# A change to a kernel

A Trainium2 kernel in Tile. Each change is traced through the code before it is run; then its result is given, and at the end why.

## The inputs

From the reference program:

~~~python
D_MODEL = 1024
BATCH = 1
SEQ = 1024
DEPTH = 2
CTX_LEN = 256
GRID_W = 64
D_MIX = D_MODEL
D_SSD = D_MIX // 2
SSD_HEAD_DIM = 64
SSD_HEADS = D_SSD // SSD_HEAD_DIM
SSD_GROUPS = 2
SSD_HPG = SSD_HEADS // SSD_GROUPS
SSD_STATE = 128
SSD_CONV = 3
SSD_CHUNK = 128
D_S5 = D_MIX - D_SSD
S5_CH = 16
S5_GROUPS = D_S5 // S5_CH
S5_STATE = 64
FFN_CONV = 3
D_FF = 2816
XBC_DIM = D_SSD + 2 * SSD_GROUPS * SSD_STATE
D_PROJ = D_SSD + XBC_DIM + 2 * SSD_HEADS + D_S5
NORM_EPS = 1e-6
kernel_name = 'hybrid_bidir_ssd_s5_flow_block'
~~~

The reference program's inputs, by name, type and shape:

~~~text
x: float32 [1, 1024, 1024]
c: float32 [1, 1024]
ctx: float32 [1, 256, 1024]
c_ctx: float32 [1024]
w_ada: float32 [2, 1024, 6144]
b_ada: float32 [2, 6144]
g_pre_mix: float32 [2, 1024]
g_post_mix: float32 [2, 1024]
g_pre_ffn: float32 [2, 1024]
g_post_ffn: float32 [2, 1024]
w_in: float32 [2, 1024, 2064]
ssd_conv_w: float32 [2, 3, 1024]
ssd_conv_b: float32 [2, 1024]
ssd_dt_bias: float32 [2, 2, 8]
ssd_a_log: float32 [2, 2, 8]
ssd_d: float32 [2, 8]
ssd_norm_g: float32 [2, 512]
s5_a_re: float32 [2, 2, 32, 64]
s5_a_im: float32 [2, 2, 32, 64]
s5_log_dt: float32 [2, 2, 32]
s5_b_re: float32 [2, 32, 64, 16]
s5_b_im: float32 [2, 32, 64, 16]
s5_c_re: float32 [2, 32, 16, 64]
s5_c_im: float32 [2, 32, 16, 64]
s5_d: float32 [2, 512]
s5_glu_w: float32 [2, 512, 512]
s5_glu_b: float32 [2, 512]
w_out: float32 [2, 1024, 1024]
ffn_w_up: float32 [2, 1024, 5632]
ffn_conv_w: float32 [2, 3, 5632]
ffn_conv_b: float32 [2, 5632]
ffn_w_down: float32 [2, 2816, 1024]
~~~

## The kernel

This version passes the check below. Parts that the changes do not touch are left out, as marked.

~~~python
import math
from contextlib import ExitStack
import concourse.bass as bass
import concourse.tile as tile
from concourse import mybir
from concourse._compat import with_exitstack
F32 = mybir.dt.float32
F32R = mybir.dt.float32r
I32 = mybir.dt.int32
AF = mybir.ActivationFunctionType
OP = mybir.AluOpType
AX = mybir.AxisListType
P = 128
D = 1024
KT = D // P
SEQ = 1024
CTX = 256
TOK = SEQ + CTX
DEPTH = 2
NCH = TOK // P
NG = 32
GP = 16
NS = 64
CH = 16
T8 = 8
GAP = 2
CA = TOK // 8 + GAP
EPS = 1e-6
MAGIC = 12582912.0
HB = 640
# ... lines 31 to 47 left out
class Kern:
# ... lines 49 to 52 left out
        self.bg, self.fg, self.late, self.flags, self.fgn, self.ytb = [], [], [], set(), 1, 2
    def pools(self):
        tc, ctx = self.tc, self.ctx
        self.const = ctx.enter_context(tc.tile_pool(name="const", bufs=1))
        self.par = ctx.enter_context(tc.tile_pool(name="par", bufs=2))
# ... lines 58 to 62 left out
        self.dram = ctx.enter_context(tc.tile_pool(name="dram", bufs=1, space=bass.MemoryType.DRAM))
    def pool(self, name, bufs=1, **kw):
        return self.tc.tile_pool(name=name, bufs=bufs, reuse_waits="tile", **kw)
    def tick(self, n=1):
        for _ in range(n):
            late, self.late = self.late, []
            for k, f in late:
                if k:
                    self.late.append((k - 1, f))
                else:
                    f()
            for _ in range(self.fgn):
                while self.fg and next(self.fg[0], StopIteration) is StopIteration:
                    self.fg.pop(0)
            while self.bg:
                it = self.bg.pop(0)
                if next(it, StopIteration) is not StopIteration:
                    self.bg.append(it)
                    break
    def defer(self, k, f):
        self.late.append((k, f))
# ... lines 84 to 87 left out
    def order(self, later, first):
        self.tc.add_manual_dep(later.ins, first.ins.name,
                               mybir.DependencyInfo(mybir.DependencyClass.NoSync, mybir.DependencyReason.DATA),
                               reason="order of a queue")
    def flag(self, name, it):
        self.flags.add(name)
        def run():
            yield from it
            self.flags.discard(name)
        return run()
    def psum(self, name="ps"):
        return self.pss.tile([P, 512], F32, name=name, tag="ps")
    def consts(self):
# ... lines 101 to 103 left out
        self.ident = c.tile([P, P], F32, name="ident")
        nc.vector.tensor_scalar(self.ident, jp, 0.0, None, op0=OP.is_equal)
# ... lines 106 to 112 left out
        self.eye16 = c.tile([P, CH], F32, name="eye16")
        nc.vector.tensor_reduce(self.eye16, self.ident.rearrange("p (b c) -> p c b", c=CH), axis=AX.X, op=OP.add)
        self.sel = c.tile([P, 32], F32, name="sel")
        nc.vector.tensor_reduce(self.sel, self.ident.rearrange("p (j r) -> p r j", r=32),
# ... lines 117 to 140 left out
    def sincos(self, s, c, x, shape):
# ... lines 142 to 153 left out
        for cc in (c2, c3, rest):
            v.scalar_tensor_tensor(r, k, -cc, r, op0=OP.mult, op1=OP.add)
# ... lines 156 to 178 left out
    def s5_tables(self, l, pool, pa):
        nc, I = self.nc, self.I
        v = nc.vector
        lam = self.par.tile([P, 2, 3, 32], F32, name="lam", bufs=1)
        pw = pool.tile([P, 2, 9, 32], F32, name="pw")
        cN = pool.tile([P, 2, GP, CH], F32, name="cN")
        bb = pool.tile([P, 2, 2, GP, CH], F32, name="bb")
        dcol = pool.tile([P, 4], F32, name="dcol")
        if True:
            if True:
# ... lines 189 to 194 left out
                for j, nm in enumerate(("s5_c_re", "s5_c_im")):
                    self.sp.dma_start(crow[:, j], dap(I[nm], l * NG * CH * NS, [[NS, P], [P * NS, 4], [1, NS]]))
# ... lines 197 to 201 left out
                for j in range(2):
                    v.tensor_tensor(rows[:, 2 + j].rearrange("p (a n) -> p a n", a=2),
                                    rows[:, j].rearrange("p (a n) -> p a n", a=2),
                                    step.unsqueeze(2).to_broadcast([32, 2, NS]), op=OP.mult)
                yield
                ps = self.psum()
                for j in range(4):
                    self.pe.transpose(ps[:, j * 32:(j + 1) * 32], rows[:, j], self.ident[:32, :32])
                nl = pa.tile([P, 4, 32], F32, name="nl")
                v.tensor_copy(nl.rearrange("p a b -> p (a b)"), ps[:, :P])
                for j in range(2):
                    ps = self.psum()
                    for b4 in range(4):
                        for h in range(2):
                            self.pe.matmul(ps[h * NS:(h + 1) * NS, b4 * P:(b4 + 1) * P], crow[:, j, b4], self.ident,
                                             start=True, stop=True, tile_position=(0, h * NS))
                    for h in range(2):
                        pp = slice(h * NS, (h + 1) * NS)
                        nc.scalar.copy(cN[pp, j], ps[pp].rearrange("p (g a c) -> p g a c", a=2, c=CH)[:, :, h])
                ps = self.psum()
                self.pe.transpose(ps[:, :4], drow, self.ident[:4, :4])
                v.tensor_copy(dcol, ps[:, :4])
                brow = pa.tile([P, 2, GP, CH], F32, name="brow", tag="big", bufs=2)
                for j, nm in enumerate(("s5_b_re", "s5_b_im")):
                    self.sp.dma_start(brow[:, j], dap(I[nm], l * NG * NS * CH, [[CH, P], [2 * NS * CH, GP], [1, CH]]))
# ... lines 227 to 236 left out
                t1 = pa.tile([P, 4, 32], F32, name="t1")
                for a, b0, n in ((1, 1, 1), (2, 1, 2), (4, 1, 4)):
                    o = slice(a + b0, a + b0 + n)
                    bs = slice(b0, b0 + n)
                    ar = pw[:, 0, a:a + 1].to_broadcast([P, n, 32])
                    ai = pw[:, 1, a:a + 1].to_broadcast([P, n, 32])
                    self.cmul(v, pw[:, 0, o], pw[:, 1, o], ar, ai, pw[:, 0, bs], pw[:, 1, bs], t1[:, :n])
# ... lines 244 to 251 left out
                self.cmul(v, fr[:, 0], fr[:, 1], nr[:, 0], pw[:, 1, 1], nl[:, 0], nr[:, 3], t1[:, 0])
                v.tensor_tensor(fr, fr, nr[:, 2:3].to_broadcast([P, 2, 32]), op=OP.mult)
                yield
                u1 = pa.tile([P, GP, CH], F32, name="u1")
                for d in range(2):
                    fb = lambda j: fr[:, j, d * GP:(d + 1) * GP].unsqueeze(2).to_broadcast([P, GP, CH])
                    self.cmul(v, bb[:, 0, d], bb[:, 1, d], fb(0), fb(1), brow[:, 0], brow[:, 1], u1)
                sq = pa.tile([P, 2, 32], F32, name="sq")
                l8 = pw[:, 0, 8], pw[:, 1, 8]
                self.cmul(v, sq[:, 0], sq[:, 1], *l8, *l8, t1[:, 0])
                for i, (re, im) in enumerate((l8, (sq[:, 0], sq[:, 1]))):
                    v.tensor_copy(lam[:, i, 0], re)
                    v.tensor_scalar(lam[:, i, 1], im, -1.0, None, op0=OP.mult)
                    v.tensor_copy(lam[:, i, 2], im)
        T = dict(lam=lam, wt=self.dram.tile([P, GP, 2, 2, P], F32, name=f"wt{l}"),
                 ct=self.dram.tile([P, NG, 3 * P], F32, name=f"ct{l}"))
        self.T[l] = T
        return pw, cN, bb, dcol
    def s5_powers(self, par, j, n, rev, dg, G):
        a = par[0][:, j, 0:n, dg:dg + G]
# ... lines 272 to 278 stand in the diff
        def put(w, gs, d):
            ps = self.psum()
# ... lines 281 to 357 stand in the diff
                              dap(kk, (7 - s) * CH, [[240, CH], [240 * CH, NG], [1, P]]))
    def s5_inputs(self, T, X, ut, pool):
        nc = self.nc
        nxt = None
        for i in range(9):
            cur, nxt = nxt, []
            if i < 8:
                U = pool.tile([P, 4, CA], F32, name="U4", bufs=2)
                self.sp.dma_start(U, ut[:, 4 * i:4 * i + 4])
                nxt.append(U)
                for g in (2 * i, 2 * i + 1):
                    W = pool.tile([P, 2, 2, P], F32, name="tabW", bufs=3)
                    self.sp.dma_start(W, T["wt"][:, g])
                    nxt.append(W)
            if i:
                for q in range(2):
                    g = 2 * i - 2 + q
                    for d in range(2):
                        ps = self.psum()
                        pv = ps[:, :2 * CA].rearrange("p (j c) -> p j c", j=2)
                        for j in range(2):
                            for h in range(2):
                                self.pe.matmul(pv[h * NS:(h + 1) * NS, j], cur[1 + q][:, d, j, h * NS:(h + 1) * NS],
                                               cur[0][:, 2 * q + h], start=True, stop=True, tile_position=(0, h * NS))
                        nc.scalar.copy(X[:, :, d * GP + g, 1 - d:1 - d + CA], pv)
                if i % 2 == 0:
                    for d in range(2):
                        self.s5_pairs(T, X, d, i // 2 - 1, False, pool)
            yield
    def s5_pairs(self, T, X, d, m, post, pool):
        v = self.nc.vector
        cs, n = CA + 1, CA // 2
        o = (d * GP + 4 * m) * cs
        a, b = ((0, 1), (2, 1))[d] if post else ((1, 2), (1, 0))[d]
        def col(c, swap=False):
            return bass.AP(tensor=X.tensor, offset=X.offset + o + c + (32 * cs if swap else 0),
                           ap=[list(X.ap[0]), [-32 * cs if swap else 32 * cs, 2], [cs, 4], [2, n]])
        lam = T["lam"][:, 0, :, d * GP + 4 * m:d * GP + 4 * m + 4].unsqueeze(3)
        lm = [lam[:, 0:1].to_broadcast([P, 2, 4, n]), lam[:, 1:3].to_broadcast([P, 2, 4, n])]
        t = pool.tile([P, 2, 4, n], F32, name="sp")
        for j in range(2):
            v.tensor_tensor(t, col(a, j == 1), lm[j], op=OP.mult)
            v.tensor_tensor(col(b), col(b), t, op=OP.add)
    def s5_scan(self, T, X, pool):
        v = self.nc.vector
        cs = CA + 1
        def col(cf, cb, swap=False):
            return bass.AP(tensor=X.tensor, offset=X.offset + cf + (32 * cs if swap else 0),
                           ap=[list(X.ap[0]), [-32 * cs if swap else 32 * cs, 2], [GP * cs + cb - cf, 2], [cs, GP]])
        lam = T["lam"][:, 1].rearrange("p r (d g) -> p r d g", d=2)
        lm = lam[:, 0:1].to_broadcast([P, 2, 2, GP]), lam[:, 1:3]
        nc_ = CTX // T8
        for s in range(CA // 2 - GAP // 2):
            if s == 0:
                continue
            if s < nc_ // 2:
                cf, cb = 2 * s + 2, nc_ - 2 - 2 * s
            else:
                cf = 2 * s + GAP + 2
                cb = CA - 2 - (2 * s - nc_)
            if s == nc_ // 2:
                v.tensor_copy(X[:, :, 0:GP, nc_ + GAP], X[:, :, 0:GP, nc_])
                v.tensor_copy(X[:, :, GP:, CA], X[:, :, GP:, 0])
# ... lines 421 to 427 stand in the diff
            yield
    def s5_save(self, X, xh, d):
        tail = self.sp.tail
        for h in range(2):
            for j in range(2):
                i = self.sp.dma_start(xh[:, h, j * NS:(j + 1) * NS, d].rearrange("g n c -> n g c"),
                                      X[h * NS:(h + 1) * NS, j, d * GP:(d + 1) * GP, d:d + CA])
                self.order(i, tail)
    def s5_out(self, T, ut, xh, yd, pool, c0=0):
        nc = self.nc
        n = CA - c0
        L = {}
        for q in range(GP + 2):
            if q < GP:
                C = self.unit(4 * P, name="tabC").rearrange("p (g d m) -> p g d m", g=2, d=2)
                self.sp.dma_start(C.rearrange("p g d m -> p g (d m)"), T["ct"][:, 2 * q:2 * q + 2, :2 * P])
                if q % 2 == 0:
                    K = self.unit(4 * P, name="tabK").rearrange("p (g m) -> p g m", g=4)
                    self.sp.dma_start(K, T["ct"][:, 2 * q:2 * q + 4, 2 * P:])
                    U = self.unit(4 * CA, name="U4").rearrange("p (g c) -> p g c", c=CA)
                    self.sp.dma_start(U, ut[:, 2 * q:2 * q + 4])
                H = self.unit(4 * CA, name="H").rearrange("p (h d c) -> p h d c", h=2, d=2)
# ... lines 450 to 456 left out
            if q % 4 == 0:
                Y = pool.tile([P, 8, CA], F32, name="Y8")
            r = 2 * (q % 2)
            ps = self.psum()
            pv = ps[:, :2 * CA].rearrange("p (j c) -> p j c", j=2)
# ... lines 462 to 466 left out
            nc.scalar.copy(Y[:, r:r + 2, c0:], pv[:, :, c0:])
            if q % 4 == 3:
                for t in range(T8):
                    self.sp.dma_start(dap(yd, ((q // 4) * P * T8 + t) * CA + c0,
                                          [[T8 * CA, CH], [CH * T8 * CA, 8], [1, n]]),
                                      Y[t * CH:(t + 1) * CH, :, c0:])
            yield
    def params(self, l, q):
        nc, I, par = self.nc, self.I, self.par
        v = nc.vector
        pr = self.prs[l] = {}
        rows = par.tile([P, P], F32, name="rows", tag="rows", bufs=1)
# ... lines 479 to 487 left out
        ps = self.psum()
        self.pe.transpose(ps[:, :r], rows[:r], self.ident[:r, :r])
        cols = par.tile([P, r], F32, name="cols")
# ... lines 491 to 494 left out
        fc = par.tile([P, 4 * nt], F32, name="fcols")
        for i in range(2):
            fr = par.tile([P, P], F32, name="frows", tag="rows", bufs=1)
# ... lines 498 to 504 left out
            ps = self.psum()
            self.pe.transpose(ps[:, :n], fr[:n], self.ident[:n, :n])
# ... lines 507 to 509 left out
        small = par.tile([P, 40], F32, name="small")
# ... lines 511 to 516 left out
        ea = par.tile([P, 16], F32, name="ea")
        self.vexp(ea, small[:, 16:32], (P, 16))
        pr["ea"] = ea
        pr["hglu_b"] = par.tile([P, 4], F32, name="hglu")
        v.tensor_scalar(pr["hglu_b"], pr["s5_glu_b"], 0.5, None, op0=OP.mult)
    def cond(self):
# ... lines 523 to 526 left out
        ps = self.psum()
        self.pe.transpose(ps[:, :16], rows, self.ident[:16, :16])
# ... lines 529 to 532 left out
    def ada(self, l, pr, blocks, tags, ahead, gap=0):
        nc, v = self.nc, self.nc.vector
        if "ada" not in pr:
            pr["ada"] = self.par.tile([P, 48, 2], F32, name="ada")
        w = self.I["w_ada"]
        nb = len(blocks)
        todo = [(i, k2) for i in range(nb) for k2 in range(4)]
        raws, ps = {}, None
        for n in range(len(todo) + ahead):
# ... lines 542 to 547 left out
            if n >= ahead:
                i, k2 = todo[n - ahead]
                raw = raws.pop(n - ahead)
                if ps is None:
                    ps = self.psum()
                for kk in range(2):
                    k = 2 * k2 + kk
                    j = k % 4
                    self.pe.matmul(ps[32 * j:32 * j + 32], self.cv[:, k, 30 - 2 * i:62 - 2 * i], raw[:, kk],
                                   start=i == 0 and k < 4, stop=i == nb - 1 and k >= 4, tile_position=(0, 32 * j))
            for _ in range(1 + gap):
                yield
        sb = self.wp.tile([P, 512], F32, name="adas", tag="adaw", bufs=1)
        nc.scalar.copy(sb, ps)
        yield
        ps = self.psum()
        m = 2 * nb
# ... lines 565 to 567 left out
        v.tensor_tensor(pr["ada"][:, c0:c0 + 4 * nb].rearrange("p (i j) r -> p i j r", j=4),
                        ps[:, :4 * m].rearrange("p (j i r) -> p i j r", j=4, r=2),
                        pr["b_ada"][:, c0:c0 + 4 * nb].rearrange("p (i j) -> p i j", j=4).unsqueeze(3)
                        .to_broadcast([P, nb, 4, 2]), op=OP.add)
    def modvec(self, pr, which):
        v, par = self.nc.vector, self.par
        a = pr["ada"]
        def g(nm):
            return pr[nm].unsqueeze(2).to_broadcast([P, 8, 2])
        if which in ("A1", "A2"):
            s0, gn = (8, "g_pre_mix") if which == "A1" else (32, "g_pre_ffn")
            t = par.tile([P, 8, 2], F32, name=which)
            v.tensor_scalar(t, a[:, s0:s0 + 8], 1.0, None, op0=OP.add)
            v.tensor_tensor(t, t, g(gn), op=OP.mult)
        else:
            s0, gn = (16, "g_post_mix") if which == "G1" else (40, "g_post_ffn")
            t = par.tile([P, 8, 2], F32, name=which)
            v.tensor_tensor(t, a[:, s0:s0 + 8], g(gn), op=OP.mult)
        pr[which] = t
    def split(self, src, nk, n=P, eng=None):
# ... lines 588 to 593 left out
        nc.scalar.copy(hi[:, :m], raw[:, :m])
# ... lines 595 to 607 left out
    def stats(self, xs, n, pool, bufs=3):
# ... lines 609 to 618 left out
        ps = self.psum()
# ... lines 620 to 625 left out
        for j0 in range(0, nt, 4):
            m = min(4, nt - j0)
            ps = self.psum()
            for j in range(m):
                self.pe.matmul(ps[:, j * P:(j + 1) * P], rs[:, j0 + j:j0 + j + 1].to_broadcast([P, P]), self.ident,
                                 start=True, stop=True)
            nc.scalar.copy(R[:, j0 * P:(j0 + m) * P], ps[:, :m * P])
# ... lines 633 to 636 left out
    def prenorm(self, xs, blk, R, A, B, out, pool, eng=None):
        nc, v = self.nc, self.nc.vector
        t0, n, _ = blk
# ... lines 640 to 646 left out
    def split_act(self, t, n, eng=None):
        hi, lo = self.unit(n, F32R, "ahi"), self.unit(n, F32R, "alo")
        self.nc.scalar.copy(hi, t)
        (eng or self.nc.vector).tensor_tensor(lo, t, hi.bitcast(F32), op=OP.subtract)
        return hi, lo
    def postnorm(self, xs, blk, G, pool, save):
        nc, v = self.nc, self.nc.vector
        t0, n, _ = blk
        R = yield from self.stats(xs, n, pool)
        for k in range(KT):
# ... lines 657 to 659 left out
            for sl, r in self.segs(t0, n):
                v.scalar_tensor_tensor(xs[k][:, sl], xs[k][:, sl], G[:, k, r:r + 1], xk[:, sl], op0=OP.mult, op1=OP.add)
# ... lines 662 to 664 left out
    def load_block(self, blk, pool):
        nc = self.nc
        t0, n, _ = blk
        xt = pool.tile([P, KT, HB], F32, name="xt", tag="big", bufs=2)
        for j in range(n // P):
# ... lines 670 to 674 left out
            for h in range(2):
                ps = self.psum()
                for k in range(4):
                    self.pe.transpose(ps[:, k * P:(k + 1) * P], t[:, (4 * h + k) * P:(4 * h + k + 1) * P], self.ident)
                nc.scalar.copy(xt[:, 4 * h:4 * h + 4, j * P:(j + 1) * P], ps.rearrange("p (k t) -> p k t", k=4))
        return [xt[:, k] for k in range(KT)]
    def save_block(self, xs, blk):
        t0, n, _ = blk
        for k in range(KT):
            self.sp.dma_start(self.xd[:, k, t0:t0 + n], xs[k])
    def store_out(self, xs, blk, pool):
        nc = self.nc
        t0, n, _ = blk
        for j in range(n // P):
            for h in range(2):
                ps = self.psum()
                for k in range(4):
                    self.pe.transpose(ps[:, k * P:(k + 1) * P], xs[4 * h + k][:, j * P:(j + 1) * P], self.ident)
                ob = pool.tile([P, 512], F32, name="ob", tag="nt")
                nc.scalar.copy(ob, ps)
# ... lines 695 to 698 left out
    def proj(self, w, H, parts):
        for b, o, n in parts:
# ... lines 701 to 703 left out
            self.tick()
    def proj_first(self, ws, a):
        o = [[(t0, n, self.psm.tile([P, 512], F32, name="mm")[:, :n]) for t0, n in BLK0[0][2]] for _ in ws]
        for k in range(KT):
            for (whi, wlo), pieces in zip(ws, o):
                for t0, n, ps in pieces:
                    self.mm3(ps, (whi[:, k:k + 1], wlo[:, k:k + 1]), a[k:k + 1], slice(t0, t0 + n), k == 0, k == KT - 1)
        def it(pieces):
            for t0, n, ps in pieces:
                yield 0, t0, n, ps
                self.tick()
        return [it(p) for p in o]
# ... lines 716 to 722 stand in the diff
            nc.scalar.copy(ub[:, :, c:c + n // T8], ps.rearrange("p (c t) -> p t c", t=T8))
        def put():
            for g in range(8):
                self.sp.dma_start(dap(ut, (8 * m + g) * CA, [[NG * CA, CH], [CH * NG * CA, T8], [1, CA]]),
                                  ub[g * CH:(g + 1) * CH])
        self.defer(0, put)
    def proj_dt(self, l, H, parts, dtT):
        nc, g = self.nc, self.nc.gpsimd
        raw = self.wp.tile([P, KT, 16], F32, name="rawdt", tag="raw")
        self.sp.dma_start(raw, self.win(l, 1536, 16))
# ... lines 733 to 736 left out
        for d in range(2):
            s = slice(32 * d, 32 * d + 8)
            nc.scalar.copy(dhi[:, :, s], raw[:, :, 8 * d:8 * d + 8])
            g.tensor_tensor(dlo[:, :, s], raw[:, :, 8 * d:8 * d + 8], dhi[:, :, s].bitcast(F32), op=OP.subtract)
        for _, t0, n, ps in self.proj((dhi, dlo), H, parts):
            h = t0 // HB
            nc.scalar.copy(dtT[64 * h:64 * h + 64, t0 - h * HB:t0 - h * HB + n], ps[:64])
    def proj_z(self, l, H, m, w, parts, xbc, pool, tanh=False):
        nc = self.nc
        for _, t0, n, ps in self.proj(w, H, parts):
# ... lines 747 to 754 left out
            self.defer(0, lambda t0=t0, n=n, zb=zb: self.sp.dma_start(xbc[m, :, t0:t0 + n], zb))
            yield
    def conv(self, raw, o, n, i, tok, xbc, pr, pool, pp):
# ... lines 758 to 760 left out
        for a in range(0, n, m):
# ... lines 762 to 765 left out
            for k in (1, 2):
                x = raw[:, b + k:b + k + c]
                if pp:
                    p = pp.tile([P, 384], F32, name="cvp")[:, :c]
# ... lines 770 to 774 left out
            self.defer(1, lambda t=t, a=a, c=c: self.sp.dma_start(xbc[4 + i, :, tok + a:tok + a + c], t))
    def proj_conv(self, l, H, i, parts, xbc, pr, halo, pool, pp, src=None):
# ... lines 777 to 779 left out
        for b in range(2):
# ... lines 781 to 792 left out
            for _, t0, n, ps in src or self.proj(w, H, part):
                p0 = t0 - HB + 2 if b else (1 if t0 < CTX else o + 1 + t0 - CTX)
                nc.scalar.copy(cv[:, p0:p0 + n], ps)
            if b:
                self.conv(cv, 0, HB + 1, i, HB - 1, xbc, pr, pool, pp)
            else:
                if ctx:
                    self.conv(cv, 0, CTX, i, 0, xbc, pr, pool, pp)
                n = HB - CTX
                self.conv(cv, o, n - 1, i, CTX, xbc, pr, pool, pp)
                g.tensor_copy(halo[:, i], cv[:, o + n - 1:o + n + 1])
    def ssd_pre(self, dtT, pr, cumr, keep, pool, S):
        nc, v = self.nc, self.nc.vector
        W = NCH * 16
        pvs = []
        for j0, m in ((0, 3), (3, 2)):
            ps = self.psum()
            for j in range(m):
                self.pe.transpose(ps[:, j * P:(j + 1) * P], dtT[:, (j0 + j) * P:(j0 + j + 1) * P], self.ident)
# ... lines 812 to 814 left out
        v3 = lambda t: t.rearrange("p (c k) -> p c k", k=16)
        x, e, s, t, q = mk("dt_x"), mk("dt_e"), mk("dt_s"), mk("dt_t"), mk("dt_q")
        for c0, m, pv in pvs:
            for d in range(2):
                v.tensor_tensor(v3(x)[:, c0:c0 + m, 8 * d:8 * d + 8], pv[:, :, 32 * d:32 * d + 8],
                                pr["dt_bias"][:, None, 8 * d:8 * d + 8].to_broadcast([P, m, 8]), op=OP.add)
        v.scalar_tensor_tensor(t, x, -1.0, x, op0=OP.mult, op1=OP.min)
        self.vexp(e, t, (P, W), pool)
        v.tensor_scalar(t, e, 2.0, None, op0=OP.add)
        v.reciprocal(s, t)
        v.tensor_tensor(s, s, e, op=OP.mult)
        v.tensor_tensor(q, s, s, op=OP.mult)
        v.tensor_scalar(t, q, 2.0 / 17, None, op0=OP.mult)
        for i in (15, 13, 11, 9, 7, 5, 3):
            v.scalar_tensor_tensor(t, t, 2.0 / i, q, op0=OP.add, op1=OP.mult)
        v.scalar_tensor_tensor(t, t, 2.0, s, op0=OP.add, op1=OP.mult)
# ... lines 831 to 837 stand in the diff
        for d in range(2):
            self.pe.matmul(v3(ps[:, :W])[:, :, 8 * d:8 * d + 8], self.tri[:, d], v3(dA)[:, :, 8 * d:8 * d + 8],
                             start=True, stop=True)
        cum = mk("cum")
        v.tensor_copy(cum, ps[:, :W])
        yield
        ps = self.psum()
        self.pe.matmul(ps[:, :W], self.ones, dA, start=True, stop=True)
        etot = keep.tile([P, W], F32, name="etot")
        te = keep.tile([P, W], F32, name="te")
# ... lines 848 to 855 left out
        ps = self.psum()
        self.pe.transpose(ps[:, :P], cum[:, :P], self.ident)
        self.pe.transpose(ps[:W - P, P:2 * P], cum[:, P:], self.ident)
# ... lines 859 to 861 left out
        g = lambda a: a.rearrange("p (c d h) -> p c d h", c=NCH, d=2)
# ... lines 863 to 866 left out
    def ssd_xe(self, xs, c, d, S, pool):
        xe = pool.tile([P, 8, 64], F32, name="xe", tag="yt", bufs=self.ytb)
        self.nc.gpsimd.tensor_tensor(xe, xs.rearrange("p (h e) -> p h e", h=8),
                                     S["te"][:, c, d].unsqueeze(2).to_broadcast([P, 8, 64]), op=OP.mult)
        return xe
    def ssd_sum(self, bt, xe):
        ps = self.psum()
# ... lines 874 to 877 left out
    def ssd_state(self, cs, S, xbc, dr, pool):
# ... lines 879 to 881 left out
        for t in range(len(cs) + 3):
# ... lines 883 to 887 left out
            if 0 <= t < len(cs):
                c, xb = cs[t], XB.pop(t)
                xt = XT[t] = pool.tile([P, 768], F32, name="xs", bufs=3)
                ps = self.psum()
                for i in range(4):
                    self.pe.transpose(ps[:, i * P:(i + 1) * P], xb[:, i], self.ident)
                nc.scalar.copy(xt[:, :512], ps)
                ps = self.psum()
                for i in range(2):
                    self.pe.transpose(ps[:, i * P:(i + 1) * P], xb[:, 4 + i], self.ident)
                nc.scalar.copy(xt[:, 512:], ps[:, :2 * P])
# ... lines 899 to 901 left out
            if 0 <= t < len(cs):
                c, xt = cs[t], XT.pop(t)
                self.sp.dma_start(dr["xt"][c], xt)
                if c != 2:
                    hb = self.ssd_chain(self.ssd_sum(xt[:, 512:], XE.pop(t)), hb, c, 1, S, pool, "hb")
                    self.defer(1, lambda c=c, hb=hb: self.sp.dma_start(dr["hb"][c], hb))
            yield
    def ssd_chain(self, cur, prev, c, d, S, pool, tag):
# ... lines 910 to 912 left out
        et = S["etot"][:, c, d].unsqueeze(2).to_broadcast([P, 8, 64])
        if prev is None:
            nc.scalar.copy(h, cur)
        elif d:
            t = pool.tile([P, 512], F32, name="hs", tag="yt", bufs=self.ytb)
            nc.scalar.copy(t, cur)
# ... lines 919 to 939 left out
    def ssd_first(self, C, hf, S, xbc, dr, pool):
# ... lines 941 to 943 left out
        if c < NCH - 1:
            hf = self.ssd_chain(self.ssd_sum(xt[:, 512:], self.ssd_xe(xt[:, :512], c, 0, S, pool)), hf, c, 0, S, pool, "hf")
        if "R" in C:
# ... lines 947 to 949 left out
            if c != 1:
                C["hb"] = pool.tile([P, 512], F32, name="hbl", bufs=2)
                self.sp.dma_start(C["hb"], dr["hb"][0 if c == NCH - 1 else c + 1])
            cb = self.psum()
            for g in range(2):
                self.pe.matmul(cb[:, g * P:(g + 1) * P], C["bc"][:, g], C["bc"][:, 2 + g], start=True, stop=True)
# ... lines 956 to 967 left out
        if "R" in C:
            M, E = C["R"]
            v.tensor_tensor(M, M, E, op=OP.add)
            for g in range(2):
                v.tensor_tensor(M[:, 4 * g:4 * g + 4], M[:, 4 * g:4 * g + 4],
                                cb[:, None, g * P:(g + 1) * P].to_broadcast([P, 4, P]), op=OP.mult)
        return hf
    def ssd_second(self, C, pr, yp, pool):
        nc, v = self.nc, self.nc.vector
        M, xs, bc = C["R"][0], C["xt"], C["bc"]
        yd = self.psum()
        for h in range(8):
            o = (h % 2) * 64
            self.pe.matmul(yd[o:o + 64, (h // 2) * P:(h // 2 + 1) * P], xs[:, h * 64:(h + 1) * 64], M[:, h],
                             start=True, stop=True, tile_position=(0, o))
        v4 = lambda a: a.rearrange("p (k t) -> p k t", k=4)
        Y = pool.tile([P, 4, P], F32, name="Y", tag="yt", bufs=self.ytb)
        nc.gpsimd.tensor_tensor(Y, C["xf"], pr["dcol"].unsqueeze(2).to_broadcast([P, 4, P]), op=OP.mult)
        v.tensor_tensor(Y, v4(yd), Y, op=OP.add)
        off = [(hp, ec) for hp, ec in zip((C["hf"], C["hb"]), C["ec"]) if hp is not None]
        for hp, ec in off:
            yo = self.psum()
# ... lines 990 to 994 left out
    def ssd_norm(self, yp, tok, xbc, Y, blks, pr, pool):
# ... lines 996 to 1000 left out
        R = yield from self.stats([yp[:, k] for k in range(4)], 2 * P, pool, 2)
        for b, (t0, n, _) in enumerate(blks):
# ... lines 1003 to 1009 left out
    def s5_gate(self, l, yd, t0, segs, pieces, Y, pr):
        nc, v = self.nc, self.nc.vector
        tot = sum(n for _, n in segs)
        G, GS = [], []
        for k in range(4):
            g = self.unit(tot, name="g5")
            for o, n in segs:
                c0 = (t0 + o) // T8 + (GAP if t0 + o >= CTX else 0)
                self.sp.dma_start(g[:, o:o + n].rearrange("p (t c) -> p t c", t=T8),
                                  yd[k * P:(k + 1) * P, :, c0:c0 + n // T8])
            G.append(g)
        yield
        for k in range(4):
            nc.scalar.activation(G[k], G[k], AF.Gelu_apprx_tanh)
            GS.append(self.split_act(G[k], tot))
        yield
        for m in range(4):
            w = self.split(dap(self.I["s5_glu_w"], l * 512 * 512 + m * P, [[512, P], [P * 512, 4], [1, P]]), 4, eng=nc.gpsimd)
            s = self.unit(tot, name="sg")
            for si, o, n in pieces:
# ... lines 1030 to 1032 left out
                v.scalar_tensor_tensor(s[:, o:o + n], s[:, o:o + n], 1.0, G[m][:, o:o + n], op0=OP.add, op1=OP.mult)
            for o, n in segs:
                nc.scalar.activation(Y[4 + m][:, o:o + n].rearrange("p (c t) -> p c t", t=T8),
                                     s[:, o:o + n].rearrange("p (t c) -> p c t", t=T8), AF.Copy, scale=0.5)
            yield
    def wout(self, l, blk, y, new, mt):
        nc = self.nc
        a = [self.split_act(y[k], blk[1]) for k in range(KT)]
        for m in range(KT):
# ... lines 1042 to 1044 left out
            for o, n in blk[2]:
                ps = self.psm.tile([P, 512], F32, name="mm")[:, :n]
                self.mm3(ps, w, a, slice(o, o + n))
                nc.scalar.copy(out[:, o:o + n], ps)
            yield
    def ffn(self, l, blk, h2, new, pr, pool, ng):
# ... lines 1051 to 1061 left out
        def up_tile(j):
            half = []
            for s in range(2):
# ... lines 1065 to 1080 left out
                self.tick()
# ... lines 1082 to 1084 left out
            nc.scalar.copy(g[:, 0], half[0])
            v.tensor_tensor(g[:, 1], half[0], g[:, 0].bitcast(F32), op=OP.subtract)
            return g[:, 0], g[:, 1]
        G, acc = {}, []
        for gi, grp in enumerate(groups):
            for j in grp:
                if j not in G:
                    G[j] = up_tile(j)
            if gi + 1 < ng:
                j = groups[gi + 1][0]
                G[j] = up_tile(j)
            for m in range(KT):
# ... lines 1097 to 1100 left out
                self.tick()
                for o, c in pieces:
                    ps = self.psm.tile([P, 512], F32, name="mm")[:, :c]
                    self.mm3(ps, w, [G[j] for j in grp], slice(o, o + c))
                    if gi == 0:
                        nc.scalar.copy(acc[m][:, o:o + c], ps)
# ... lines 1107 to 1109 left out
    def mods(self, l, cbs, which, par=False, gap=0):
        if par:
            yield from self.params(l, self.sp)
        yield from self.ada(l, self.prs[l], cbs, ("adaw",), 1, gap)
        for w in which:
            self.modvec(self.prs[l], w)
    def chain(self, l, blk, mt, out, pool):
        pr = self.prs[l]
        yield from self.postnorm(mt, blk, pr["G1"], pool, True)
        R = yield from self.stats(mt, blk[1], pool)
        yield from self.prenorm(mt, blk, R, pr["A2"], pr["ada"][:, 24:32], out, pool)
    def s5_setup(self, l, side, engw, engc):
        pt = self.stack.enter_context(self.pool(f"tp{l}", side=side))
        with self.pool(f"s5a{l}", side=side) as pa:
            tp = yield from self.s5_tables(l, pt, pa)
        with self.pool(f"tab{l}", side=side) as pb:
            yield from self.s5_tabw(l, self.T[l], tp, pb, engw)
            for _ in range(4):
                yield
            yield from self.s5_tabc(l, self.T[l], tp, pb, engc)
    def open_keep(self, l):
        es = ExitStack()
        return es, es.enter_context(self.pool(f"keep{l}", side="right"))
    def layer(self, l, H):
        nc, dr = self.nc, self.dram
        pr = self.prs[l]
# ... lines 1136 to 1138 left out
        yd = dr.tile([512, T8, CA], F32, name=f"yd{l}")
        xh = dr.tile([GP, 2, P, 2, CA], F32, name=f"xh{l}")
        ut = dr.tile([P, NG, CA], F32, name=f"ut{l}")
        xbc = dr.tile([12, P, TOK], F32, name=f"xbc{l}")
        ds = dict(xt=dr.tile([NCH, P, 768], F32, name=f"xt{l}"), hb=dr.tile([NCH, P, 512], F32, name=f"hb{l}"),
                  cum=dr.tile([NCH * 16, P], F32, name=f"cum{l}"))
        p0, p1 = [[(b, o, n) for o, n in BLK0[b][2]] for b in range(2)]
        pz = [(0, CTX, HB - CTX)] + p1 if last else p0 + p1
        halo = self.par.tile([P, 8, 2], F32, name="halo")
        lefts, es = ExitStack(), ExitStack()
        rights, keep = self.open_keep(l) if l else self.keep0
        S = {}
        with self.inp0 if l == 0 else ExitStack() as es0:
            pool = self.pin if l == 0 else es0.enter_context(self.pool(f"in{l}", side="right"))
            conv = lambda i, p, pp=None, src=None: self.proj_conv(l, H, i, p, xbc, pr, halo, pool, pp, src)
            for i in range(4):
                conv(i, p0, None, self.first.pop(0) if l == 0 and i < 2 else None)
            if l:
                while self.fg:
                    self.tick()
                self.flush()
                self.before.close()
                self.fgn = 1
            T = self.T[l]
            dtT = self.unit(HB, name="dtT")
        with self.pool(f"u{l}") as pu:
# ... lines 1165 to 1178 stand in the diff
                conv(4, p0 + p1)
                conv(5, p0 + p1)
                while "in" in self.flags:
                    self.tick()
            nc.gpsimd.memset(X[:, :, 0:GP, 0], 0.0)
            def recur():
                yield from self.s5_scan(T, X, px)
                for d in range(2):
                    for m in range(4):
                        self.s5_pairs(T, X, d, m, True, post)
                        yield
            scan = recur()
            def go(n):
                for _ in range(n):
                    next(scan, None)
            post = lefts.enter_context(self.pool(f"sp{l}"))
            with self.pool(f"cp{l}") as pp, self.pool(f"pre{l}") as p2:
                sg = self.ssd_pre(dtT, pr, ds["cum"], keep, p2, S)
                next(sg)
                for i in (6, 7):
                    conv(i, pz, pp)
                    next(sg, None)
                    go(14)
                next(sg, None)
            with self.pool(f"cq{l}", 2) as pp:
# ... lines 1204 to 1215 stand in the diff
            ws = [wz(0), wz(1)]
            st = self.ssd_state([1, 0] + list(range(NCH - 1, 1, -1)), S, xbc, ds, p3)
            self.fg, self.fgn = [st], 2
            for _ in self.proj_z(l, H, 0, ws[0], pz, xbc, pool):
                pass
            for d in range(2):
                self.s5_save(X, xh, d)
            for _ in self.proj_z(l, H, 1, ws[1], pz, xbc, pool):
                pass
            while self.fg:
                self.tick()
            self.flush()
        lefts.close()
        pool = rights.enter_context(self.pool(f"ssda{l}", side="right"))
        first = 0 if not last else 2
        C = {c: self.ssd_loads(c, ds, xbc, c >= first, pool) for c in range(first + 2)}
        self.fgn = 1
        Y, mt = [], []
        def work():
            with self.pool(f"zb{l}") as p2:
                for m in (2, 3):
                    yield from self.proj_z(l, H, m, wz(m), pz, xbc, p2, True)
                self.flush()
            for _, n, _ in blks:
                Y.append([self.unit(n, name="Y") for _ in range(KT)])
            with self.pool(f"so{l}") as p2:
                yield from self.s5_out(T, ut, xh, yd, p2, CTX // T8 + GAP if last else 0)
            for b, (t0, n, ps) in enumerate(blks):
                sg = ps if b == 0 else [(0, n)]
                yield from self.s5_gate(l, yd, t0, sg, [(0, o, c) for o, c in ps], Y[b], pr)
        bg = work()
        def fill(it, n):
            for _ in range(n):
                next(it, None)
        pl = pool
        pool = rights.enter_context(self.pool(f"ssd{l}", side="right"))
        self.ytb = 3
        hf, norms = None, []
        for t in range(NCH + 2):
            if t + 1 < NCH and t + 1 not in C:
                C[t + 1] = self.ssd_loads(t + 1, ds, xbc, t + 1 >= first, pl)
            if t < NCH:
# ... lines 1258 to 1261 left out
            if first <= c < NCH:
# ... lines 1263 to 1275 left out
        rights.close()
        pn = es.enter_context(self.pool(f"n{l}", 3))
        pm = es.enter_context(self.pool(f"m{l}", 8))
# ... lines 1279 to 1281 left out
        for _ in range(7):
# ... lines 1283 to 1286 left out
        self.before = es
        self.stack = fs = ExitStack()
        pg = fs.enter_context(self.pool(f"f{l}", 2))
        self.fgn = 2
        self.fg = [self.chain(l, blks[1], mt1, H2[1], pn)]
        if not last:
            self.bg += [self.flag("A1", self.mods(1, range(4), ("A1",), True)),
                        self.s5_setup(1, "right", (g, g), (g, g))]
        self.fcb = 4 if last else 3
        H = [[], []]
        def finish(b, acc):
            blk = blks[b]
            yield from self.postnorm(acc, blk, pr["G2"], pn, not last)
            if last:
                yield from self.store_out(acc, blk, pn)
            else:
                R = yield from self.stats(acc, blk[1], pn)
                yield from self.prenorm(acc, blk, R, self.prs[1]["A1"], self.prs[1]["ada"], H[b], pn)
        for b, blk in enumerate(blks):
            acc = self.ffn(l, blk, H2[b], new, pr, pg, 3 if last else 5)
            if not last:
                while "A1" in self.flags:
                    self.tick()
                if b == 0:
                    self.bg.append(self.mods(1, range(4, 12), ("G1", "A2", "G2")))
            self.fg.append(finish(b, acc))
        while self.bg or last and self.fg:
            self.tick()
        self.flush()
        fs.close()
        return H
    def run(self):
# ... lines 1319 to 1321 left out
        self.xd = self.dram.tile([P, KT, TOK], F32, name="xd")
        self.prs = [None] * 2
        self.T = [None] * 2
        H = [[], []]
        v, g = nc.vector, nc.gpsimd
        self.keep0 = self.open_keep(0)
        self.tabs = ExitStack()
        pt = self.tabs.enter_context(self.pool("tp0", side="right"))
        def run(it):
            try:
                while True:
# ... lines 1333 to 1339 stand in the diff
            self.cond()
            par = self.params(0, g)
            next(par)
            it = self.ada(0, self.prs[0], range(4), ("raw", "wlo", "adaw", "raw", "wlo"), 5)
            for _ in range(3):
                next(it)
            xt = self.load_block(BLK0[0], pool)
            for _ in range(5):
                next(it)
            next(par)
            st = self.stats(xt, HB, p2)
            next(st)
            for _ in range(3):
                next(it)
            next(st)
            for _ in range(3):
                next(it)
            R = run(st)
# ... lines 1358 to 1360 left out
            ws = [self.split(self.win(0, (4 + i) * P), KT, eng=g) for i in range(2)]
            run(self.prenorm(xt, BLK0[0], R, *a, H[0], p2, g))
            self.first = self.proj_first(ws, H[0])
            tb = self.s5_tables(0, pt, pa)
            next(tb)
            xt1 = self.load_block(BLK0[1], pool)
            st = self.stats(xt1, HB, p2)
            next(st)
            run(par)
            next(tb)
            R = run(st)
            tp = run(tb)
# ... lines 1373 to 1383 stand in the diff
            H = self.layer(l, H)
        self.before.close()
@with_exitstack
def tile_flow_block(ctx: ExitStack, tc: tile.TileContext, ins, out):
    Kern(ctx, tc, ins, out).run()
_INS = ["x", "c", "ctx", "c_ctx", "w_ada", "b_ada", "g_pre_mix", "g_post_mix", "g_pre_ffn", "g_post_ffn",
        "w_in", "ssd_conv_w", "ssd_conv_b", "ssd_dt_bias", "ssd_a_log", "ssd_d", "ssd_norm_g",
        "s5_a_re", "s5_a_im", "s5_log_dt", "s5_b_re", "s5_b_im", "s5_c_re", "s5_c_im", "s5_d",
        "s5_glu_w", "s5_glu_b", "w_out", "ffn_w_up", "ffn_conv_w", "ffn_conv_b", "ffn_w_down"]
_OUTS = [((1, SEQ, D), "float32")]
def kernel(**inputs):
# ... lines 1395 to 1397 left out
    from concourse import mybir as _mybir
    from concourse.bass_utils import run_bass_kernel_spmd as _run
# ... lines 1400 to 1413 left out
~~~

## The check

Each version is built for the chip and then run in the instruction-level simulator with its race detector on. The run must end, and the outputs must be finite and agree with the reference within bounds. A version can fail by a data race, a semaphore race, a deadlock, NaN or inf, wrong values, a read of memory that it has not written, or a refusal by the build. The simulator fills memory that was never written with NaN and refuses most reads of bytes that still belong to an earlier tile. Tile gives a tile its slot at its first write; tiles of one tag take their slots in the order in which the code first writes them, while other ready work may be reordered; a deadlock over slots is found when the kernel is built. The race detector takes semaphore waits and drains, with what follows from them, as order. Queue order serves between TensorE's matmuls and transposes, except in the row-tile case below; on another engine it does not order a compute instruction's write after an earlier compute instruction's read, whatever the distance. It also counts as data races, when nothing orders them, two engines on one PSUM bank and 32-partition quadrant, reads included; two matmuls from different row tiles of one tiling mode into one bank and quadrant; and two Pool instructions in which different Q7 cores both read or both write the same 16 partitions, the cores being counted from each operand's start partition. A wait on an engine's compute instruction covers its earlier compute instructions. Most reads of SBUF or PSUM bytes last written under another tensor's name are refused, padding included.

## Change 1, to the kernel above

~~~diff
--- before.py
+++ after.py
@@ -272,7 +272,7 @@
         if rev:
             a = a[:, ::-1]
         return a.rearrange("p k g -> p g k").unsqueeze(3).to_broadcast([P, G, n, CH])
-    def s5_tabw(self, l, T, par, pool, engs):
+    def s5_tabw(self, l, T, par, pool, engs, nb=2, lag=0):
         nc = self.nc
         pw, cN, bb, dcol = par
         G = 2
@@ -281,77 +281,84 @@
             for g in range(G):
                 for j in range(2):
                     self.pe.transpose(ps[:, (2 * g + j) * P:(2 * g + j + 1) * P],
-                                        w[j][:, g].rearrange("p k c -> p (k c)"), self.ident)
-            ws = pool.tile([P, G, 2 * P], F32, name="ws")
+                                      w[j][:, g].rearrange("p k c -> p (k c)"), self.ident)
+            ws = pool.tile([P, G, 2 * P], F32, name="ws", bufs=1 if nb == 2 else 3)
             nc.scalar.copy(ws.rearrange("p g n -> p (g n)"), ps)
             self.defer(1, lambda: self.sp.dma_start(T["wt"][:, gs, d].rearrange("p g j n -> p g (j n)"), ws))
         for e in range(GP // G):
             for d in range(2):
                 gs = slice(G * e, G * e + G)
                 dg = d * GP + G * e
-                w = [pool.tile([P, G, 9, CH], F32, name=f"w{j}", bufs=2)[:, :, :8] for j in range(2)]
+                w = [pool.tile([P, G, 9, CH], F32, name=f"w{j}", bufs=nb)[:, :, :8] for j in range(2)]
                 t = pool.tile([P, G, 9, CH], F32, name=f"t{d}")[:, :, :8]
                 bq = lambda j: bb[:, j, d, gs].unsqueeze(2).to_broadcast([P, G, 8, CH])
                 self.cmul(engs[d], w[0], w[1], self.s5_powers(par, 0, 8, d == 0, dg, G),
                           self.s5_powers(par, 1, 8, d == 0, dg, G), bq(0), bq(1), t)
-                self.defer(0, lambda w=w, gs=gs, d=d: put(w, gs, d))
+                self.defer(lag, lambda w=w, gs=gs, d=d: put(w, gs, d))
                 yield
-    def s5_tabc(self, l, T, par, pool, engs):
+    def s5_tabc(self, l, T, par, pool, engs, nb=2, lag=0):
         nc, v = self.nc, self.nc.vector
         pw, cN, bb, dcol = par
         ct = T["ct"]
         kk = self.dram.tile([NG, CH, 15 * CH], F32, name=f"kk{l}")
         G = 2
-        bds = pool.tile([P, 2, 2, 4, 2, CH], F32, name="bds", tag="ws")
-        nc.gpsimd.memset(bds, 0.0)
-        def put(cc, pk, d, g0, e):
+        bds = [pool.tile([P, 2, 2, 4, 2, CH], F32, name="bds", tag="ws", bufs=1 if nb == 2 else 3)
+               for _ in range(2 if lag else 1)]
+        for bd in bds:
+            nc.gpsimd.memset(bd, 0.0)
+        st = {}
+        def store(cc, d, g0):
             k1 = 0 if d else 1
             for j in range(2):
                 for h in range(2):
                     self.sp.dma_start(dap(ct, (j * NS * NG + 2 * g0 + h) * 3 * P + d * P,
                                           [[NG * 3 * P, NS], [2 * 3 * P, G], [1, P]]),
                                       cc[j][h * NS:(h + 1) * NS, :, k1:k1 + 8].rearrange("p g k c -> p g (k c)"))
+        def put(cc, bd, q, d, e):
+            if e == 0:
+                st["pk"] = self.psum()
+            pk = st["pk"]
             k0 = 1 if d else 0
             for g in range(G):
                 i = G * e + g
                 for j in range(2):
-                    self.pe.matmul(pk[32 * i:32 * i + 32, :P],
-                                     bds[:, d, j, i].rearrange("p a c -> p (a c)"),
-                                     cc[j][:, g, k0:k0 + 8].rearrange("p k c -> p (k c)"),
-                                     start=j == 0, stop=j == 1, tile_position=(0, 32 * i))
-        def fold(pk, kks, q, d):
+                    self.pe.matmul(pk[32 * i:32 * i + 32, :P], bd[:, d, j, i].rearrange("p a c -> p (a c)"),
+                                   cc[j][:, g, k0:k0 + 8].rearrange("p k c -> p (k c)"),
+                                   start=j == 0, stop=j == 1, tile_position=(0, 32 * i))
+            if e == 0:
+                return
             pkv = pk[:, :P].rearrange("p (k c) -> p k c", c=CH)
             if d == 0:
+                kks = st["kks"] = pool.tile([P, 15, CH], F32, name="kks")
                 v.tensor_copy(kks[:, 7:15], pkv)
                 v.scalar_tensor_tensor(kks[:, 7], self.eye16, dcol[:, q:q + 1], kks[:, 7], op0=OP.mult, op1=OP.add)
             else:
+                kks = st["kks"]
                 v.tensor_copy(kks[:, 0:7], pkv[:, 0:7])
                 v.tensor_tensor(kks[:, 7], pkv[:, 7], kks[:, 7], op=OP.add)
                 self.defer(1, lambda: self.sp.dma_start(dap(kk, q * P * 240, [[240, P], [1, 240]]),
                                                         kks.rearrange("p k c -> p (k c)")))
         for q in range(4):
-            kks = pool.tile([P, 15, CH], F32, name="kks")
+            bd = bds[q % len(bds)]
             for d in range(2):
                 eng = engs[d]
                 for h in range(2):
                     pp = slice(h * NS, (h + 1) * NS)
-                    nc.scalar.copy(bds[pp, d, :, :, h, :], bb[pp, :, d, 4 * q:4 * q + 4])
-                pk = self.psum()
+                    nc.scalar.copy(bd[pp, d, :, :, h, :], bb[pp, :, d, 4 * q:4 * q + 4])
                 for e in range(2):
                     g0 = 4 * q + G * e
                     gs = slice(g0, g0 + G)
                     dg = d * GP + g0
                     t = pool.tile([P, G, 9, CH], F32, name=f"t{d}")
-                    cc = [pool.tile([P, G, 9, CH], F32, name=f"w{j}", bufs=2) for j in range(2)]
+                    cc = [pool.tile([P, G, 9, CH], F32, name=f"w{j}", bufs=nb) for j in range(2)]
                     cq = lambda j: cN[:, j, gs].unsqueeze(2).to_broadcast([P, G, 9, CH])
                     self.cmul(eng, cc[0], cc[1], self.s5_powers(par, 0, 9, d == 1, dg, G),
                               self.s5_powers(par, 1, 9, d == 1, dg, G), cq(0), cq(1), t)
                     eng.tensor_scalar(cc[1], cc[1], -1.0, None, op0=OP.mult)
-                    self.defer(0, lambda cc=cc, pk=pk, d=d, g0=g0, e=e: put(cc, pk, d, g0, e))
-                    if e == 1:
-                        self.defer(0, lambda pk=pk, kks=kks, q=q, d=d: fold(pk, kks, q, d))
+                    self.defer(min(lag, 1), lambda cc=cc, d=d, g0=g0: store(cc, d, g0))
+                    self.defer(lag, lambda a=(cc, bd, q, d, e): put(*a))
                     yield
-        for _ in range(4):
+        for _ in range(4 + lag):
             yield
         for s in range(T8):
             self.sp.dma_start(ct[s * CH:(s + 1) * CH, :, 2 * P:],
@@ -421,7 +428,9 @@
             cur = col(cf, cb)
             t1 = pool.tile([P, 2, 2, GP], F32, name="sc1", bufs=2)
             t2 = pool.tile([P, 2, 2, GP], F32, name="sc2", bufs=2)
-            v.tensor_tensor(t1, col(cf - 2, cb + 2), lm[0], op=OP.mult)
+            i = v.tensor_tensor(t1, col(cf - 2, cb + 2), lm[0], op=OP.mult)
+            if s == 1:
+                self.order(i, self.after)
             v.tensor_tensor(t2, col(cf - 2, cb + 2, True), lm[1], op=OP.mult)
             v.tensor_tensor(cur, cur, t1, op=OP.add)
             v.tensor_tensor(cur, cur, t2, op=OP.add)
@@ -716,7 +725,7 @@
     def proj_u(self, l, H, m, parts, ut, pool):
         nc = self.nc
         w = self.split(self.win(l, 1552 + m * P), KT, eng=nc.gpsimd)
-        ub = pool.tile([P, T8, CA], F32, name="ub")
+        ub = pool.tile([P, T8, CA], F32, name="ub", bufs=2)
         nc.gpsimd.memset(ub[:, :, CTX // T8:CTX // T8 + GAP], 0.0)
         for _, t0, n, ps in self.proj(w, H, parts):
             c = t0 // T8 + (GAP if t0 >= CTX else 0)
@@ -831,7 +840,7 @@
         dt = mk("dt")
         v.scalar_tensor_tensor(dt, x, 0.0, t, op0=OP.max, op1=OP.add)
         dA = x
-        v.scalar_tensor_tensor(v3(dA), v3(dt), -1.0, pr["ea"][:, None, :].to_broadcast([P, NCH, 16]),
+        self.after = v.scalar_tensor_tensor(v3(dA), v3(dt), -1.0, pr["ea"][:, None, :].to_broadcast([P, NCH, 16]),
                                op0=OP.mult, op1=OP.mult)
         yield
         ps = self.psum()
@@ -1165,14 +1174,18 @@
             for m in range(4):
                 self.proj_u(l, H, m, p0 + p1, ut, pu)
             self.proj_dt(l, H, p0 + p1, dtT)
+            while "tabs" in self.flags:
+                self.tick()
             self.flush()
+        if l == 0:
+            self.tab.close()
+            self.tabs.close()
+        self.fgn = 1
         px = lefts.enter_context(self.pool(f"X{l}"))
         X = px.tile([P, 2, 32, CA + 1], F32, name="X")
         with self.pool(f"inb{l}", side="right") as pool:
             conv = lambda i, p, pp=None: self.proj_conv(l, H, i, p, xbc, pr, halo, pool, pp)
             with self.pool(f"si{l}") as pu:
-                while "tabw" in self.flags:
-                    self.tick()
                 it = self.s5_inputs(T, X, ut, pu)
                 next(it)
                 self.fg.insert(0, self.flag("in", it))
@@ -1204,12 +1217,8 @@
                 for i in range(4):
                     conv(i, p1, pp)
                     go(10)
-            while "tabs" in self.flags:
-                self.tick()
             self.flush()
             go(200)
-        if l == 0:
-            self.tabs.close()
         wz = lambda m: self.split(self.win(l, m * P), KT, eng=g)
         with self.pool(f"za{l}", side="right") as pool, self.pool(f"st{l}") as p3:
             self.ytb = 3
@@ -1333,7 +1342,6 @@
                     next(it)
             except StopIteration as e:
                 return e.value
-        ptab = self.tabs.enter_context(self.pool("tab0", side="right"))
         self.inp0 = ExitStack()
         self.pin = self.inp0.enter_context(self.pool("in0", side="right"))
         with self.pool("r0", side="right") as pool, self.pool("nr0", 3, side="right") as p2, self.pool("s5a0") as pa:
@@ -1373,11 +1381,14 @@
             run(self.prenorm(xt1, BLK0[1], R, *a, H[1], p2))
             self.save_block(xt, BLK0[0])
             self.save_block(xt1, BLK0[1])
+        self.tab = ExitStack()
+        ptab = self.tab.enter_context(self.pool("tab0"))
         def tabs():
-            self.fgn = 2
-            yield from self.flag("tabw", self.s5_tabw(0, self.T[0], tp, ptab, (g, v)))
-            self.fgn = 1
-            yield from self.s5_tabc(0, self.T[0], tp, ptab, (g, v))
+            a = 0, self.T[0], tp, ptab, (g, v), 6, 2
+            yield from self.s5_tabw(*a)
+            yield from self.s5_tabc(*a)
+        self.fgn = 2
+        self.fg = [self.flag("tabs", tabs())]
         self.fg = [self.flag("tabs", tabs())]
         self.bg = [self.mods(0, range(4, 12), ("G1", "A2", "G2"), False, 1)]
         for l in range(DEPTH):
~~~

### Trace

**Step 1. The hunks in order.**
- `s5_tabw`: parameters `nb=2, lag=0`; tag `ws` gets 1 or 3 slots, tags `w0`/`w1` get `nb`, and `put` is deferred by `lag`.
- `s5_tabc`: one or two `bds` tiles in tag `ws`; new `store`; `put` now allocates `pk` and `kks` through `st` and does the fold; the trailing wait becomes `range(4 + lag)` yields.
- `s5_scan`: a manual edge from the `s == 1` multiply to `self.after`.
- `proj_u`: `ub` gets 2 slots.
- `ssd_pre`: `self.after` holds the dA instruction.
- `layer`: the wait on `tabs` moves to the end of the `u` pool, then `tab` and `tabs` close and `fgn` becomes 1; the `tabw` wait and the later `tabs` wait go.
- `run`: pool `tab0` moves to the left side; `tabs()` no longer sets `fgn`; `fgn = 2` is set outside, and `self.fg` is assigned twice. The layer-0 call passes `nb=6, lag=2`.

**Step 2. The double assignment of `fg`.** Does the table work run twice? `flag` adds the name at once, but `run()` and `tabs()` are generators and start nothing until `next`. The first generator is dropped unstarted. The second discards `"tabs"` when it ends, and the name is in a set, so the wait ends. Harmless.

**Step 3. Slots of tag `ws`, layer 0.** `ws` is `2*256*4 = 2048` bytes a partition; `bds` is `2*2*4*2*16*4 = 2048`. Three slots. With `fgn = 2` and lag 2, several `ws` tiles come after both `bds` memsets in the code. Is there a cycle? `bds` waits for earlier `ws` tiles, whose stores depend on their own copies and need nothing of `bds`. The late `ws` tiles have one slot left, and each is freed by its own store to `T["wt"]`, which needs nothing of `bds`. The printed dependencies make no cycle when slots come from a free pool.

**Step 4. Slots of `w0`/`w1`, `pk`, `kks`.** Six `w` slots; a put runs three ticks after its iteration, so at two iterations a tick up to six or so tiles await their puts. The transposes of the oldest need no newer `w` tile, so no cycle. Puts stay in FIFO order because `tick` re-appends in order, hence `st["pk"]` from `e == 0` is met by its own `e == 1`, and `kks` by its own `d == 1`. In `put`, `i` picks quadrant `32 * i`, so each `start` clears only its own quadrant.

**Step 5. The meaning of a delay in ticks.** `tick` takes `late` first: `if k: self.late.append((k - 1, f))`, else it runs `f()`. A function deferred with k in tick T runs in tick T+k+1. After that the tick advances `self.fg[0]` `fgn` times. Here `fgn` is 2, set before the generator starts; the printed layer-0 code changes it only by `self.fgn = 1` after the `tabs` loop (`self.fgn = 1` under `if l` is for layer 1).

**Step 6. Counting layer 0.** `s5_tabw` yields `8*2 = 16` times, `s5_tabc` `4*2*2 = 16` times. Advances 1 and 2 fall in tick 1, so advance n falls in tick `ceil(n/2)`.
- First `s5_tabc` trip (advance 17): tick 9, its put in tick 12.
- Middle, q=2, d=1, e=1 (advance 28): tick 14, put in tick 17. That put defers the `kk` store with k=1, so it is issued in tick 19.
- Last, q=3, d=1, e=1 (advance 32): tick 16, put in tick 19, and the `kk` store `self.defer(1, lambda: self.sp.dma_start(dap(kk, q * P * 240, ...` is issued in tick 21.

**Step 7. When is `kk` read?** After the loop, `for _ in range(4 + lag): yield` gives six yields, advances 33 to 38. Advance 39 leaves the loop and issues the eight DMAs `self.sp.dma_start(ct[s * CH:...], dap(kk, (7 - s) * CH, [[240, CH], [240 * CH, NG], [1, P]]))`. Advance 39 is the first in tick 20. Does tick 20's `late` part issue the q=3 store first? In tick 20 that entry only goes from k=1 to k=0. It runs in tick 21. So the reads come before the store in the code.

**Step 8. Does parity or an early flush save it?** Had the last trip been first in its tick T, advance N+7 would fall in tick T+3, sooner still against a store in T+5. With `fgn = 1` the read would come in T+7 after the store in T+5, so the six yields fit one advance per tick, not two. `self.flush()` in layer 0 is printed only after the `tabs` loop. By then the generator has gone past advance 39, since the flag falls only at its end. Lines 84 to 87, 701 to 703 and 777 to 792 are left out; nothing printed shows a flush or a change of `fgn` between ticks 19 and 20.

**Step 9. What the read meets.** Group stride in `kk` is `240 * CH = 3840` elements and q covers `P * 240 = 30720`, eight groups. The read spans `NG = 32` groups, so groups 24 to 31 are read before any instruction writes them. `kk` is a fresh DRAM tile. Tile orders accesses as the code gives them: the late store becomes a write after the read, ordered but too late. So this is no race; the bytes are simply unwritten, and go into `ct[:, 24:, 2 * P:]`, which `s5_out` loads as `K`.

**Step 10. Layer 1.** There `lag=0`, the generator sits in `bg` and advances at most once a tick. Last put T+1, store T+3, read at advance N+5, tick T+5 or later. Sound.

**Step 11. The rest.** `self.after` is set before the first printed yield of `ssd_pre`, and `next(sg)` precedes the first `go(14)`, where `s == 1` is met; both instructions are on VectorE, and the edge runs in queue order. Pool order on the left: `u0` closes, then `tab0`, then `X0` opens. On the right, `in0` closes before `tp0`. `ub` with two slots keeps its deferred stores. The space total cannot be formed from the printed lines.

**Step 12. Forecast.** One fault stands, and it depends on issue order in the code, not on a schedule: the eight `kk` reads precede the q=3 store by one tick. The forecast is a read of never-written DRAM, with NaN as its next consequence. The left-out lines are the only doubt.

Verdict before the run: it reads memory that it has not written, or goes out of bounds (chance of passing: 8 in 100).

### Result

The version produced NaN or inf.

~~~text
NonfiniteError: kk0_1427 has 16384 nan elements, 25%
~~~

## Trying a fix

Steps 6, 7 and 9 found this fault. `kk0_1427` is layer 0's `kk`; the eight reads each cover 32*16*128 = 65536 elements, and groups 24 to 31 give 8*16*128 = 16384 of them, the reported 25%. The wait must span five ticks at either parity.

~~~diff
--- before.py
+++ after.py
@@ -359,5 +359,5 @@
                     self.defer(lag, lambda a=(cc, bd, q, d, e): put(*a))
                     yield
-        for _ in range(4 + lag):
+        for _ in range(4 + 3 * lag):
             yield
         for s in range(T8):
~~~

With lag 2 there are ten yields, advances 33 to 42, so advance 43 issues the reads in tick 22, after the q=3 store of tick 21. At the other parity nine yields would be needed, and ten cover it. Layer 1 keeps four. No tile or slot is added, so space is unchanged; two more ticks may shift background work. The main risk is a second fault that the NaN stopped short of showing. Chance of passing: 84 in 100.

The patched version passed the check.

The pass confirms that the `kk` reads now follow the last store, and that no second fault shows in this check; the patched version was not run on a chip. The patch cures the fault and keeps the lag, the six `w` slots and two advances a tick. It gives up two ticks before the reads of `kk` in layer 0. Nothing printed shows another place that needs the same mend.

## Why change 1 failed

The rule that decides the case is the code's tick order: Tile orders accesses as the code gives them, so a store issued after its read cannot feed it. It comes from the `late` list of `tick`, counted in ticks, set against trailing yields, counted in advances. In the first kernel `lag` did not exist and `self.fgn = 1` was set before `s5_tabc`, so the read came no sooner than T+5 and the store at T+3.

A chip would be harmed (not run): nothing fills those bytes before the read, so arbitrary data goes into `ct`, which `s5_out` loads as `K`.

The trace in hindsight. The forecast had the right cause: step 7 decided it. It named a read of never-written DRAM with NaN "as its next consequence"; the run reported the NaN itself.

One statement is too wide: step 5 says that the printed layer-0 code changes `fgn` only after the `tabs` loop by `self.fgn = 1`, but `layer` changes it again later, as in `self.fg, self.fgn = [st], 2`. Those changes come after the table generator has ended, so the count stands.

Step 8 rested on left-out lines. The size of the unwritten part, exactly the groups of the last store, agrees with its count and speaks against an early flush or a changed `fgn` there. The pass of the patched version settles the slot and pool-order doubts of steps 3, 4 and 11.

To carry over. When a change lengthens a deferral or raises how many generator steps one tick takes, convert both the last store's delay and the trailing yields into ticks, and check that the last store is still issued before the read that needs it.
